# A change to a kernel

A Trainium2 kernel in raw Bass. Each change is traced through the code before it is run; then its result is given, and at the end why.

## The inputs

From the reference program:

~~~python
D_MODEL = 1024
BATCH = 1
SEQ = 512
DEPTH = 1
CHUNK = 64
N_META = 16
N_PAD = CHUNK - N_META
EPS = 1e-6
SSD_EXPAND = 2
SSD_D_INNER = SSD_EXPAND * D_MODEL
SSD_HEAD_DIM = 64
SSD_N_HEADS = SSD_D_INNER // SSD_HEAD_DIM
SSD_N_GROUPS = 8
SSD_HEADS_PER_GROUP = SSD_N_HEADS // SSD_N_GROUPS
SSD_D_STATE = 128
SSD_CONV_W = 4
SSD_CONV_DIM = SSD_D_INNER + 2 * SSD_N_GROUPS * SSD_D_STATE
SC_WIDTH = D_MODEL
SC_CONV_W = 3
N_BRANCH = 2
PEER_HEADS = 8
PEER_N_KEYS = 128
PEER_N_EXPERTS = PEER_N_KEYS * PEER_N_KEYS
PEER_D_KEY = 256
PEER_HALF = PEER_D_KEY // 2
PEER_TOPK = 16
PEER_BLOCK = CHUNK
PROJ_SIZES = (
    SSD_D_INNER,
    SSD_D_INNER,
    SSD_N_GROUPS * SSD_D_STATE,
    SSD_N_GROUPS * SSD_D_STATE,
    SSD_N_HEADS,
    SC_WIDTH,
    SC_WIDTH,
    SC_WIDTH,
    N_BRANCH * D_MODEL,
)
PROJ_TOTAL = sum(PROJ_SIZES)
MIX_WIDTH = D_MODEL
ATTN_WIDTH = MIX_WIDTH // 2
N_HEADS = 8
HEAD_DIM = ATTN_WIDTH // N_HEADS
POOL_WIDTH = MIX_WIDTH - ATTN_WIDTH
def setup_inputs(seed=0):
    out = dict(first_inputs(seed))
    for name, value in second_inputs(seed + 1).items():
        if name != "x":
            out[name + "_2"] = value
    return out
def setup_inputs(seed=0):
    import zlib
    import numpy as np
    out = dict(_drawn_inputs(seed))
    spreads = {}
    factors = {'ssd_conv_b': 3.663, 'ssd_d': 12.163, 'ssd_norm': 3.027, 'ln_ffn': 3.686}
    for name, (base, spread) in spreads.items():
        noise = np.random.default_rng([zlib.crc32(name.encode()), seed]).standard_normal(out[name].shape)
        drawn = base * np.exp(spread * noise) if base else spread * noise
        out[name] = __import__('jax').numpy.asarray(drawn.astype(out[name].dtype))
    for name, factor in factors.items():
        out[name] = (out[name] * factor).astype(out[name].dtype)
    return out
~~~

## The kernel

This version passes the check below. Parts that the changes do not touch are left out, as marked.

~~~python
import itertools
from contextlib import ExitStack
import numpy as np
import concourse.bass as bass
from concourse import mybir
F32 = mybir.dt.float32
U32 = mybir.dt.uint32
ALU = mybir.AluOpType
ACT = mybir.ActivationFunctionType
AX = mybir.AxisListType
MUL, ADD, SUB = ALU.mult, ALU.add, ALU.subtract
T = 512
NT = 4
META = 16
WSLOT = 2304
G = 8
# ... lines 17 to 30 left out
SCANS = ((0, 1), (1, 4))
GROUPS = ((0, 1), (1, 2), (2, 4))
SECOND = (("attend", 0, 2), ("attend", 2, 3), ("feed", 0, 3), ("attend", 3, 4), ("feed", 3, 4), ("out", 3, 4))
VPE = (1, 2)
VW = 1.5
SX = 1.8
# ... lines 37 to 55 left out
class Count:
    def __init__(self, sem):
        self.sem, self.n, self.names, self.counted = sem, 0, {}, False
    def up(self, *name):
        self.n += 1
        if name:
            self.names[name] = self.n
        return self.sem, 1
    def mark(self, *name):
        self.names[name] = self.n
    def at(self, *name):
        return self.sem, self.names[name] if self.counted else 1
    def last(self):
        return self.sem, self.n
    def value(self, n):
        return self.sem, n
class Waits:
    def __init__(self, e):
        self.e, self.had = e, {}
    def wait_ge(self, sem, n):
        if n > self.had.get(sem.name, 0):
            self.had[sem.name] = n
            self.e.wait_ge(sem, n)
# ... lines 79 to 82 left out
class Plan:
    def __init__(self):
        self.units, self.bank, self.slot, self.loads = [], {}, {}, []
# ... lines 86 to 89 left out
        self.use = [None] * 8
        self.p = self.v = 0.0
        self.stage = None
    def add(self, *u, p=0.0, v=0.0):
        self.units.append(u)
        self.p += p
        self.v += v
    def take(self, key, which, emptied):
        i = self.rings[which][self.turn[which] % len(self.rings[which])]
        self.turn[which] += 1
        self.hold(key, i, emptied)
    def hold(self, key, i, emptied):
        self.bank[key] = (i, self.use[i])
        self.use[i] = emptied
    def load(self, key, src, n, emptied, place=None):
# ... lines 105 to 109 left out
        old = held[k - n_] if k >= n_ else ("dve", "h2e", NT - 1) if place == "last" else None
# ... lines 111 to 114 left out
def group(t0, t1):
    nt = t1 - t0
    m0 = META if t0 == 0 else 0
    chunks = ([(0, 16, None)] if m0 else []) + [(m0 + 128 * c, 128, c) for c in range(nt)]
    return nt, m0, m0 + 128 * nt, 128 * nt, chunks
def first_column(q, back):
    return max(0, group(*SCANS[q])[1] - back)
def scan_of(s):
    return 1 if s else 0
def columns_of(s):
    t0, t1 = GROUPS[s]
    first = t0 - SCANS[scan_of(s)][0]
    return t1 - t0, 128 * (t1 - t0), 128 * first, first
def before_chunk(q, g, c):
    n = len(group(*SCANS[q])[4])
    if c >= 2:
        return g, c - 2
    return (g - 1, c + 2 * ((n - 1 - c) // 2)) if g else None
# ... lines 133 to 136 left out
def merge(pl, *streams):
    live = [[0.0, s, *x] for *x, s in ((y[1], y[2] if len(y) > 2 else 1.0, y[0]) for y in streams) if s is not None]
    while live:
        one = min(live, key=lambda x: x[0])
        p, v = pl.p, pl.v
        if next(one[1], None) is None:
            live.remove(one)
            continue
        one[0] += max(pl.p - p, pl.v - v) * one[3] + one[2]
        yield True
def until(word, step):
    for x in step:
# ... lines 149 to 151 left out
def plan_turn(pl, tag, cols):
# ... lines 153 to 155 left out
    for s in range(len(cols)):
        for half in range(2):
            pl.take(("turn", tag, s, half), ("two", "five")[half] if tag == ("ch", 1) else "lo",
# ... lines 159 to 161 left out
def plan_scan(pl, A, q, t0, t1):
    nt, m0, n, nr, chunks = group(t0, t1)
    nc_ = len(chunks)
    pl.add("phase", ("mixer", q))
    pl.stage = ("mixer", q, 0)
    yield from plan_turn(pl, ("mix", q), list(range(nt)) + ([1] if m0 else []))
# ... lines 168 to 170 left out
    else:
        pl.take(("dt", q), "lo", ("dve", "dt", q))
    pl.add("dt", q, p=nc_ * mmc(64))
    yield True
    def steps():
        pl.add("steps", q, v=2.0)
    def decay():
        if q:
            pl.hold(("cum", q), 7, ("act", "decay", q))
# ... lines 180 to 188 stand in the diff
                pl.load(("wsc", q, j, 0), A["wsc"][j, :, 0:2048], 2048, ("pe", "sprod", q, j, 1))
            elif s_ == 0:
                pl.load(("wsc", q, j, 1), A["wsc"][j, :, 2048:3072], 1024, ("pe", "sprod", q, j, 0))
            pl.take(("sprod", q, j, s_), "lo", {2: ("act", "keepx", q, j), 1: ("dve", "times", q, j),
                                                0: ("dve", "short", q, j)}[s_])
# ... lines 194 to 197 left out
    def group_units(g):
        def product(s_):
            if s_ % 2 == 0:
                pl.load(("wg", q, g, s_ // 2), A["wg"][g, s_ // 2], 2048, ("pe", "prod", q, g, s_ + 1))
            pl.take(("prod", q, g, s_), "lo", ("act", "xin", q, g, s_))
            pl.add("prod", q, g, s_, p=mmc(n))
        def zproduct(half):
            if half == 0:
                pl.load(("wg", q, g, 2), A["wg"][g, 2], 2048, ("pe", "zprod", q, g, (nt - 1) // 2))
            pl.take(("zprod", q, g, half), "lo", ("act", "z", q, g, half))
# ... lines 208 to 214 left out
    def pipeline(units, begin):
        for k in range(len(units) + 2):
            for lag in range(3):
                if 0 <= k - lag < len(units) and units[k - lag][lag] is not None:
                    units[k - lag][lag]()
            if k in begin:
# ... lines 221 to 242 stand in the diff
        def across(c):
            col, w_, k = chunks[c]
            pl.take(("outer", q, g, c), "hi", ("dve", "state", q, g, c))
            pl.add("outer", q, g, c, p=256 / 600.0)
            if k is not None:
                yield True
                pl.take(("y", q, g, c), "hi", ("dve", "yin", q, g, c))
                pl.add("y", q, g, c, p=(256 + 256 + 256) / 600.0)
                yield True
            pl.add("state", q, g, c, v=vc(256) * (3 if k is not None else 1))
# ... lines 253 to 261 stand in the diff
            if c:
                yield from across(c - 1)
    for step in range(G + 1):
        if step == 1:
            yield "clear"
        if q:
            pl.stage = ("mixer", q, step)
        lead = (group_units(step) if step < G else []) + (short_units(step - 1) if step else [])
        if step == G:
# ... lines 271 to 277 stand in the diff
    if q < 2:
        pl.stage = ("late", q)
        pl.add("ynorm", q, 1, v=nt * vc(256))
    def gate_products(j):
        pl.load(("wgate", q, j), A["wgate"][j], 2048, ("pe", "oprod", q, j, 1))
        pl.take(("oprod", q, j, 0), "hi", ("act", "gates", q, j))
# ... lines 284 to 289 left out
    for j in range(AHEAD_GATES[q] - 1):
        yield from gate_products(j)
    if q == 2:
        yield "gated"
    for i in range(4 * nt):
        pl.take(("yturn", q, i), "lo", ("act", "yturn", q, i))
        pl.add("yturn", q, i, p=0.48)
        yield True
    yield from gate_products(AHEAD_GATES[q] - 1)
    pl.stage = ("sum", q)
    for j in range(8):
        if j >= AHEAD_GATES[q]:
            yield from gate_products(j)
        pl.take(("oprod", q, j, 2), "lo", ("dve", "mg", q, j))
# ... lines 304 to 312 left out
    for hf in range(2):
        for part in range(2):
            pl.load(("wo", q, hf, part), A["wo"][hf, part], 2048, ("pe", "wo", q, hf, part, nt - 1))
            for t in range(nt):
                if part == 0:
                    pl.take(("wo", q, hf, t), "lo", ("dve", "wo", q, hf, t))
                pl.add("wo", q, hf, part, t, p=mmc(512, 4), v=part * vc(512))
                yield True
def plan_choose(pl, A, q, t0, t1, done):
    nt = t1 - t0
# ... lines 323 to 325 left out
        pl.stage = ("query", q)
    if q == 0:
        pl.rings.update(lo=(0, 1, 2), hi=(3, 4, 5))
    yield from plan_turn(pl, ("ch", q), range(nt))
# ... lines 330 to 374 left out
def plan_attend(pl, A, t0, t1):
    nt = t1 - t0
    nr = 128 * nt
    pl.add("phase", ("attend", t0))
    pl.stage = ("attend", t0)
# ... lines 380 to 398 left out
    def decay(hs):
# ... lines 400 to 402 left out
    def value(part, t):
# ... lines 404 to 458 left out
    pl.stage = ("heads", t0)
# ... lines 460 to 486 left out
    pl.stage = ("wout", t0)
# ... lines 488 to 494 left out
def plan_feed(pl, A, t0, t1, outs=()):
    nt = t1 - t0
    nr = 128 * nt
    pl.add("phase", ("feed", t0))
    pl.stage = ("feed", t0)
# ... lines 500 to 526 left out
        pl.stage = ("feed", t0, j // 6)
# ... lines 528 to 550 left out
        pl.stage = ("down", t0, hf)
# ... lines 552 to 607 left out
def make_plan(A):
# ... lines 609 to 613 left out
    def main(pl):
        scan = [plan_scan(pl, A, q, t0, t1) for q, (t0, t1) in enumerate(SCANS)]
# ... lines 616 to 622 left out
        pl.rings.update(lo=(0, 1), hi=(3, 4))
        yield from until("normed", choose[1])
        pl.stage = ("query", 1)
        yield from until("gated", sums[2])
        yield from until("scored0", choose[1])
        pl.stage = ("top", 1)
        yield from until("chosen", choose[1])
        pl.stage = ("late", 2)
        yield from merge(pl, (choose[1], 0.001), (sums[2], CY))
        pl.rings.update(lo=(0, 1, 2), hi=(3, 4, 5))
        yield from choose[2]
        for what, t0, t1 in SECOND:
# ... lines 635 to 642 left out
            elif what == "feed":
                yield from plan_feed(pl, A, t0, t1, [(a, b) for w_, a, b in SECOND if w_ == "feed" and b <= t0])
            else:
                yield from plan_out(pl, A, t0, t1)
# ... lines 647 to 656 left out
    pl = Plan()
    rows = plan_experts(pl)
    given, waits_for = 0, next(rows)
    def more():
        nonlocal given, waits_for
        if waits_for is not None and waits_for not in done:
# ... lines 663 to 669 left out
        elif x is not None:
            given += x
        return x is not None
    due, spent = 0.0, {}
    for r, stage, cost in costs(pl):
# ... lines 675 to 681 left out
        due += sum(n * max(0.0, min(spent[stage], i + 1) - max(begun, i)) for i, n in enumerate(parts))
# ... lines 683 to 686 left out
def build(nc, A, out):
    with ExitStack() as ctx:
        sem = lambda n: ctx.enter_context(nc.semaphore(n))
        sbx = lambda cx, n, s, d=F32: cx.enter_context(nc.sbuf_tensor(n, s, d))
        sb = lambda n, s, d=F32: sbx(ctx, n, s, d)
        pe, act, dve = Count(sem("pe_done")), Count(sem("act_done")), Count(sem("dve_done"))
        counts = {"pe": pe, "act": act, "dve": dve}
        landed = [sem(f"weights_landed{i}") for i in range(NW + 7)]
        gathered = [sem(f"rows_landed{i}") for i in range(NR)]
        stored = [sem(f"stored{t}") for t in range(NT)]
# ... lines 697 to 702 stand in the diff
        W = {k: vec[:, a:b] for k, (a, b) in VEC.items()}
        ident, ut, sl, neg, ones = C["ident"], C["ut"], C["sl"], C["neg"], C["ones"]
        h2 = sb("h2", [128, NT, 1024])
        wdt = sb("wdt", [128, 256])
        wsm = sb("wsm", [128, 64])
# ... lines 708 to 726 left out
        st = sb("st", [128, G, 256])
# ... lines 728 to 730 left out
        bank = [ctx.enter_context(nc.psum_tensor(f"ps{i}", [128, 512], F32)) for i in range(6)]
# ... lines 732 to 734 left out
        M, S, CH, AT, FD = {}, {}, {}, {}, {}
# ... lines 736 to 749 left out
        def scan_parts(q):
            nt, m0, n, nr, chunks = group(*SCANS[q])
            nc_ = len(chunks)
# ... lines 753 to 755 left out
            for i in range(2):
                parts += [(f"xdt{i}", [128, 256]), (f"xw{i}", [128, 256]), (f"btm{i}", [128, 128])]
                parts += [(f"sla{i}", [128, 4, 128]), (f"cbm{i}", [128, 128]), (f"mt{i}", [128, 4, 128])]
            parts += [(k, [128, nc_, 32]) for k in ("dt", "av", "ea", "et")]
            turns_ = [(f"dD{i}", [128, 2, 128]) for i in range(2)]
            return wide_, parts, turns_, [("ac", [128, nc_, 32])], [("te", [128, nc_, 32])]
# ... lines 762 to 776 left out
        with ExitStack() as pm:
# ... lines 778 to 785 left out
            wide_, parts, turns_, ac, te = scan_parts(0)
            o = lay(m, arena, 0, [("yh", [128, 8, 256]), ("uT", [128, 8, 144]), ("scT", [128, 8, 128])])
            o = lay(m, arena, o, wide_ + parts + turns_ + ac + te)
            lay(m, arena, o - 512, [(f"sp{i}", [128, 64]) for i in range(3)])
            o = lay(S[0], arena, o, sum_parts(0) + [("mg", [128, 8, 128])])
            m = M[1] = {}
            wide_, parts, turns_, ac, te = scan_parts(1)
            after = lay(m, arena, 0, [("yh", [128, 8, 768]), ("scT", [128, 8, 384]), ("uT", [128, 8, 384])])
            aside = ("dt", "av", "ea", "et", "cbm1")
# ... lines 795 to 797 left out
            lay(m, wT, 0, ac)
# ... lines 799 to 822 left out
        with ExitStack() as pk:
# ... lines 824 to 830 left out
            for what, t0, t1 in SECOND:
                nt = t1 - t0
                nr = 128 * nt
                with ExitStack() as pa:
# ... lines 835 to 845 left out
                        if ("at", t0) in PLAIN:
                            m["rb"] = sbx(pa, f"rba_{t0}", [128, 128])
                    else:
                        m = FD[t0] = {}
                        m["hT"] = sbx(pa, f"hT2_{t0}", [128, 8, nr]) if t0 else fh
# ... lines 851 to 856 stand in the diff
                t0, t1 = SCANS[q]
                nt, m0, n, nr, chunks = group(t0, t1)
                rows = [(h2[:, t0 + t, :], 128, m0 + 128 * t, x_in[t0 + t]) for t in range(nt)]
                if m0:
                    rows.append((xm, 16, 0, meta_in))
                return rows, M[q]["uT"], W["lnmix"], sm[:, 40 + t0:40 + t0 + nt] if q else sm[:, 8:8 + len(rows)]
# ... lines 863 to 885 left out
        def y_norms(q, part):
            nt, nr, off, first = columns_of(q)
            g = slice(0, 7) if part == 0 else slice(7, 8)
            return [x[:, :, g] for x in [M[scan_of(q)]["ss"][:, first:first + nt, :]] + [S[q][f"rs{i}"] for i in range(3)]]
        def past(t):
            return lf[:, 0, :] if t == 1 else lfs[:]
        def diag_of(tag):
            if tag == ("ch", 1):
                return CH[1]["diag"]
            return M[1]["tmpx0"] if tag == ("mix", 1) else diag
        def up_of(t0, j):
            return AT[t0][f"up{j % 2}" if f"up{j % 2}" in AT[t0] else "up0"]
        def yh_of(q, c, g):
            return M[q]["yh"][:, g, 256 * c:256 * c + 256]
        pl = make_plan(A)
# ... lines 901 to 907 left out
        job_of = {u: i for i, u in enumerate(jobs)}
        consumers = ("dot", "vrow", "rows")
        narrow = NR0 + sum(4 if u[0] == "rows" else 1 for u in pl.units[:pl.units.index(("chosen", 1, 1, PIECES[1] - 1))]
                           if u[0] in consumers)
        slots, user, slot_of, before_of, value_of = [7, 8, 9, 10, 5, 6, 0, 1, 2, 3, 4], {}, [], [], []
        for i in range(len(jobs)):
# ... lines 914 to 919 left out
            value_of.append(16 if user.get(s) is None else value_of[user[s]] + 16)
            user[s] = i
        def sync(e):
# ... lines 923 to 930 left out
            for u in pl.units:
                if u[0] == "load":
# ... lines 933 to 938 left out
                    slot, value = pl.slot[key]
# ... lines 940 to 946 left out
        def gpsimd(e):
            w = Waits(e)
            def gather(i):
# ... lines 950 to 958 left out
                if before_of[i] is not None:
                    old = jobs[before_of[i]]
                    w.wait_ge(*(pe.at("rows", *old[1:3]) if old[0] == "row" else dve.at(*old)))
# ... lines 962 to 968 left out
            w.wait_ge(*pe.at("turn", ("mix", 0), SCANS[0][1]))
# ... lines 970 to 985 left out
        def tensor(e):
            w = Waits(e)
            def mm(o, l, r, start, stop):
                return e.matmul(o, l, r, start=start, stop=stop, skip_group_check=True)
            def ps(*key):
                i, before = pl.bank[key]
                if before is not None:
                    w.wait_ge(*counts[before[0]].at(*before[1:]))
                return bank[i]
            def weights(*key):
                slot, value = pl.slot[key]
                w.wait_ge(landed[slot], value)
                return wr[slot]
            for u in pl.units:
# ... lines 1000 to 1002 left out
                elif kind == "turn":
# ... lines 1004 to 1006 left out
                    if tag == ("mix", 0) and s == 0:
                        b = ps("turn", tag, s, 0)
# ... lines 1009 to 1011 left out
                    if tag in IDLE:
                        b = ps("turn", tag, s, 0)
                        for _ in range(IDLE[tag]):
                            mm(b[:, 0:128], ident, ident, True, True)
                    if tag in PLAIN:
                        for half in range(2):
                            b = ps("turn", tag, s, half)
# ... lines 1019 to 1031 left out
                    for half in range(2):
                        b = ps("turn", tag, s, half)
# ... lines 1034 to 1040 left out
                elif kind == "spread":
                    tag = u[1]
                    b = ps(*u)
# ... lines 1044 to 1046 left out
                elif kind == "dt":
                    q = u[1]
                    m = M[q]
                    nt, m0, n, nr, chunks = group(*SCANS[q])
                    b = ps("dt", q)
                    w.wait_ge(wdt_in, 16)
                    w.wait_ge(*act.at("turned", ("mix", q)))
                    for c, (col, w_, _) in enumerate(chunks):
# ... lines 1055 to 1058 left out
                elif kind == "decay":
                    q = u[1]
                    m = M[q]
                    nt, m0, n, nr, chunks = group(*SCANS[q])
                    b = ps("cum", q)
# ... lines 1064 to 1069 stand in the diff
                elif kind == "prod":
                    _, q, g, s_ = u
                    m = M[q]
                    n = group(*SCANS[q])[2]
                    wt = weights("wg", q, g, s_ // 2)
                    so = 1024 * (s_ % 2)
                    b = ps(*u)
# ... lines 1077 to 1081 left out
                elif kind == "zprod":
                    _, q, g, half = u
                    m = M[q]
                    nt, m0, n, nr, chunks = group(*SCANS[q])
                    wt = weights("wg", q, g, 2)
                    b = ps(*u)
# ... lines 1088 to 1093 left out
                elif kind == "sprod":
                    _, q, j, s_ = u
                    m = M[q]
                    nt, m0, n, nr, chunks = group(*SCANS[q])
# ... lines 1098 to 1100 left out
                    b = ps(*u)
# ... lines 1102 to 1105 left out
                elif kind == "back":
                    _, q, g, c = u
                    col, w_, _ = group(*SCANS[q])[4][c]
                    xg = M[q][f"xc{g % 2}"]
                    b = ps(*u)
                    w.wait_ge(*act.at("xc", q, g, 3))
# ... lines 1112 to 1122 stand in the diff
                    xg = M[q][f"xc{g % 2}"]
                    b = ps(*u)
                    mm(b[:, 0:128], xg[:, 2, col:col + 128], xg[:, 3, col:col + 128], True, True
                       ).then_inc(*pe.up(*u))
                elif kind == "outer":
                    _, q, g, c = u
                    m = M[q]
                    col, w_, _ = group(*SCANS[q])[4][c]
                    b = ps(*u)
# ... lines 1132 to 1134 left out
                elif kind == "y":
                    _, q, g, c = u
                    m = M[q]
                    col, w_, k = group(*SCANS[q])[4][c]
                    xg, dg = m[f"xc{g % 2}"], m[f"dD{g % 2}"]
                    b = ps(*u)
# ... lines 1141 to 1143 left out
                    w.wait_ge(*dve.at("mt", q, g, c))
                    w.wait_ge(*act.at("xdt", q, g, c))
                    for h in range(4):
                        mm(b[:, 64 * h:64 * h + 64], m[f"mt{c % 2}"][:, h, :], m[f"xdt{c % 2}"][:, 64 * h:64 * h + 64],
                           False, False)
                    if c or q:
                        w.wait_ge(*(dve.at("state", q, g, c - 1) if c else
                                    dve.at("state", q - 1, g, len(group(*SCANS[q - 1])[4]) - 1)))
                    mm(b[:, 256:512], xg[:, 3, col:col + 128], st[:, g, :], False, True).then_inc(*pe.up(*u))
                    pe.mark("scanned", q, g)
                elif kind == "yturn":
# ... lines 1155 to 1157 left out
                    b = ps(*u)
# ... lines 1159 to 1165 left out
                elif kind == "oprod":
                    _, q, j, k = u
                    nt, nr, off, first = columns_of(q)
                    m = M[scan_of(q)]
                    wt = weights("wgate", q, j) if k < 2 else weights("wso", q, j, k)
                    base = 1024 if k == 1 else 0
                    if k < 2:
                        src, off = m["uT"], off + group(*SCANS[scan_of(q)])[1]
                    else:
                        src, off = (S[q]["ynT"], 0) if k == 2 else (m["scT"], off)
                    b = bank[pl.bank["oprod", q, j, k - 1][0]] if k % 2 else ps(*u)
# ... lines 1177 to 1404 left out
        def scalar(e):
# ... lines 1406 to 1414 left out
            def softplus(e_, w_, l, *tag):
                w.wait_ge(*dve.at("negabs", *tag))
                e.activation(e_, l, ACT.Exp).then_inc(*act.up("sp_exp", *tag))
# ... lines 1418 to 1428 left out
            for u in pl.units:
# ... lines 1430 to 1433 left out
                elif kind == "norm":
# ... lines 1435 to 1439 left out
                    if normed is not None:
                        w.wait_ge(*dve.at("rsqrt", normed))
                    normed = tag
                    for s, (src, w_, col, landed_) in enumerate(rows):
                        if landed_ is not None:
# ... lines 1445 to 1452 left out
                elif kind == "turn":
# ... lines 1454 to 1459 left out
                    for half in range(2):
                        b = bank[pl.bank["turn", tag, s, half][0]]
                        w.wait_ge(*pe.at("turn", tag, s, half))
                        for k in range(4):
                            kk = 4 * half + k
                            e.activation(dst[:, kk, col:col + w_], b[:, 128 * k:128 * k + w_], ACT.Copy,
                                         scale=gv[:, kk:kk + 1]).then_inc(*act.up("turn", tag, s, half))
# ... lines 1467 to 1477 left out
                elif kind == "steps":
                    q = u[1]
                    m = M[q]
                    if q == 0:
                        e.activation(aneg[:], W["alog"], ACT.Exp).then_inc(*act.up("aexp"))
                    softplus(*[m[f"sp{i}"][:] for i in range(3)], "dt", q)
                elif kind == "decay":
                    q = u[1]
# ... lines 1486 to 1491 stand in the diff
                        e.activation(m["te"][0:w_, c, :], m["te"][0:w_, c, :], ACT.Exp).then_inc(*act.up())
                        e.activation(m["et"][:, c, :], b[:, 256 + 32 * c:288 + 32 * c], ACT.Exp
                                     ).then_inc(*act.up("decay", q))
                elif kind == "conv":
                    _, q, g, s_ = u
                    m = M[q]
                    n = group(*SCANS[q])[2]
                    x, tx = m[f"xp{xp_of[u]}"], m[f"tmpx{s_ % 2}"]
                    b = bank[pl.bank["prod", q, g, s_][0]]
                    if xp_from[u] is not None:
                        w.wait_ge(*dve.at(*xp_from[u]))
                    if q == 0:
                        e.activation(x[:, 0:3], C["zero"], ACT.Copy).then_inc(*act.up())
                    else:
                        w.wait_ge(*act.at("hist", q - 1, g, s_))
                        e.activation(x[:, 0:3], hist[:, 4 * g + s_, :], ACT.Copy).then_inc(*act.up())
                    w.wait_ge(*pe.at("prod", q, g, s_))
                    c0, c1 = (first_column(q, 3), first_column(q, 0)) if s_ == 3 else (0, 0)
                    e.activation(x[:, 3 + c0:3 + n], b[:, c0:n], ACT.Copy).then_inc(*act.up("xin", q, g, s_))
                    w.wait_ge(*act.last())
                    e.activation(hist[:, 4 * g + s_, :], x[:, n:n + 3], ACT.Copy).then_inc(*act.up("hist", q, g, s_))
# ... lines 1513 to 1515 left out
                    e.activation(tx[:, c1:n], x[:, c1:n], ACT.Copy, scale=W["convw"][:, q4:q4 + 1]
                                 ).then_inc(*act.up("tap", q, g, s_))
                elif kind == "smooth":
                    _, q, g, s_ = u
                    xg = M[q][f"xc{g % 2}"][:, s_, first_column(q, 0) if s_ == 3 else 0:]
                    w.wait_ge(*dve.at("conv", q, g, s_))
                    e.activation(xg, xg, ACT.Silu,
                                 bias=W["convb"][:, 4 * g + s_:4 * g + s_ + 1]).then_inc(*act.up("xc", q, g, s_))
                elif kind == "zkeep":
                    _, q, g, half = u
                    m = M[q]
                    nt = group(*SCANS[q])[0]
# ... lines 1528 to 1535 left out
                    if half == 0:
                        for j in range(2):
                            e.activation(m[f"dD{g % 2}"][:, j, :], ident, ACT.Copy,
                                         scale=W["dskip"][:, 2 * g + j:2 * g + j + 1]).then_inc(*act.up("dD", q, g))
                elif kind == "keepx":
                    _, q, j = u
                    n = group(*SCANS[q])[2]
                    b = bank[pl.bank["sprod", q, j, 2][0]]
                    w.wait_ge(*pe.at("sprod", q, j, 2))
                    if j:
# ... lines 1546 to 1564 stand in the diff
                    col, w_, k = group(*SCANS[q])[4][c]
                    b = bank[pl.bank["back", q, g, c][0]]
                    w.wait_ge(*pe.at("back", q, g, c))
                    old = before_chunk(q, g, c)
                    if old is not None:
                        w.wait_ge(*pe.at("outer" if group(*SCANS[q])[4][old[1]][2] is None else "y", q, *old))
                    e.activation(m[f"btm{c % 2}"][0:w_, :], b[0:w_, 256:384], ACT.Copy).then_inc(*act.up())
                    for h in range(4):
                        e.activation(m[f"xdt{c % 2}"][0:w_, 64 * h:64 * h + 64], b[0:w_, 64 * h:64 * h + 64], ACT.Copy,
                                     scale=m["dt"][0:w_, c, 4 * g + h:4 * g + h + 1]
                                     ).then_inc(*act.up("xdt", q, g, c))
# ... lines 1576 to 1588 stand in the diff
                    k = group(*SCANS[q])[4][c][2]
                    if k is not None:
                        b = bank[pl.bank["y", q, g, c][0]]
                        w.wait_ge(*pe.at("y", q, g, c))
                        for h in range(4):
                            e.activation(st[:, g, 64 * h:64 * h + 64], st[:, g, 64 * h:64 * h + 64], ACT.Copy,
                                         scale=m["et"][:, c, 4 * g + h:4 * g + h + 1]).then_inc(*act.up("stscale", *u))
# ... lines 1596 to 1598 left out
                        for h in range(4):
                            e.activation(yc[:, 64 * h:64 * h + 64], b[:, 256 + 64 * h:320 + 64 * h], ACT.Copy,
                                         scale=m["ea"][:, c, 4 * g + h:4 * g + h + 1]).then_inc(*act.up("yoff", *u))
                elif kind == "yss":
                    _, q, g, c = u
                    m = M[q]
                    k = group(*SCANS[q])[4][c][2]
# ... lines 1606 to 1615 left out
                elif kind == "yturn":
# ... lines 1617 to 1625 left out
                    for j in range(per * i, per * i + per):
                        o = nr * (j - per * i)
                        e.activation(S[q]["ynT"][:, j, :], b[:, o:o + nr], ACT.Copy, scale=W["normg"][:, j:j + 1]
# ... lines 1629 to 1642 left out
                elif kind == "query":
# ... lines 1644 to 1649 left out
                    e.activation(CH[q][f"q_sb{h % 2}"].rearrange("p a b -> p (a b)"), b[:, 0:2 * nr], ACT.Copy
                                 ).then_inc(*act.up("query", q, h))
                elif kind == "score":
# ... lines 1653 to 1656 left out
                    e.activation(CH[q]["s_sb"][:, 2 * h:2 * h + 2, :].rearrange("p a b -> p (a b)"), b[:, 0:2 * nr],
                                 ACT.Copy).then_inc(*act.up("score", q, h))
                elif kind == "chosen" and u[3] == PIECES[u[1]] - 1:
                    _, q, t, piece = u
                    w.wait_ge(*dve.at("softin", t))
                    e.activation(gate[:, t, :], gate[:, t, :], ACT.Exp).then_inc(*act.up("softexp", t))
# ... lines 1663 to 1681 left out
                elif kind == "val" and u[2]:
# ... lines 1683 to 1685 left out
                    if ("at", t0) in PLAIN:
                        w.wait_ge(*dve.at("diag", ("at", t0), 0))
                        e.activation(vt[:, t0 + t, :], b[:], ACT.Copy, scale=se[:, 9:10]).then_inc(*act.up("val", t0, t))
                    else:
                        e.activation(vt[:, t0 + t, :], b[:], ACT.Copy).then_inc(*act.up("val", t0, t))
# ... lines 1691 to 1709 left out
                elif kind == "texp":
# ... lines 1711 to 1718 left out
                    e.activation(AT[t0][f"pT{h % deep}"][:, 0:kn], b[:, 0:kn], ACT.Copy).then_inc(*act.up("texp", t, h))
                elif kind == "aturn":
# ... lines 1721 to 1724 left out
                    e.activation(AT[t0]["mx"][:, 0:4, 128 * (t - t0):128 * (t - t0) + 128],
                                 b[:].rearrange("p (k e) -> p k e", k=4), ACT.Copy).then_inc(*act.up("aturn", t))
# ... lines 1727 to 1769 left out
                elif kind == "index":
# ... lines 1771 to 1773 left out
                    e.activation(eidxT[:, t, :], b[:, 0:128], ACT.Copy).then_inc(*act.up("index", t))
                elif kind == "wturn":
                    t = u[1]
                    w.wait_ge(*dve.at("dot", t, 127))
                    before = max((x for x in VPE if x < t), default=None)
                    if t and t - 1 not in VPE:
                        w.wait_ge(*dve.at("vrow", t - 1, 127))
                    if before is not None:
                        w.wait_ge(*pe.at("wturn", before))
# ... lines 1783 to 1787 left out
                elif kind == "rows":
                    _, t, k = u
                    if k % 4 == 0:
                        r = k // 4
                        for z in ((0, 1) if r == 0 else (r + 1,) if r < 7 else ()):
                            w.wait_ge(*dve.at("wzset"))
                            w.wait_ge(*act.at("wturn", t))
                            before = max((x for x in VPE if x < t), default=None)
                            if z > 1 or before is not None:
                                w.wait_ge(*pe.at("rows", *((t, 4 * z - 5) if z > 1 else (before, 27 + 4 * z))))
# ... lines 1798 to 1813 left out
            e.activation(sm[:, 32:33], sm[:, 33:34], ACT.Copy).then_inc(*act.up("kept"))
        def vector(e):
# ... lines 1816 to 1871 left out
            def top16(parts):
                k = [dve.n] * len(parts)
                for step in range(5):
                    r = 0 if step < 3 else 8
                    for i, (v16, i16, x) in enumerate(parts):
                        v8, i8 = v16[:, r:r + 8], i16[:, r:r + 8]
                        w.wait_ge(*dve.value(k[i]))
# ... lines 1879 to 1885 left out
            for u in pl.units:
# ... lines 1887 to 1916 left out
                elif kind == "steps":
                    q = u[1]
                    m = M[q]
                    nt, m0, n, nr, chunks = group(*SCANS[q])
                    dt, av, te, ac = m["dt"], m["av"], m["te"], m["ac"]
# ... lines 1922 to 1928 left out
                    for c, (col, w_, _) in enumerate(chunks):
                        w.wait_ge(*pe.at("dt", q, len(chunks) - 1))
# ... lines 1931 to 1934 left out
                    e.tensor_copy(flat(dt), flat(av)).then_inc(*dve.up())
                    then()
                    e.tensor_tensor(av[:], dt[:], bmid(aneg[:], len(chunks)), MUL).then_inc(*dve.up("av", q))
                elif kind == "decay":
                    q = u[1]
                    te, ac = M[q]["te"], M[q]["ac"]
                    chunks = group(*SCANS[q])[4]
                    b = bank[pl.bank["cum", q][0]]
                    w.wait_ge(*pe.at("cum", q))
                    for c, (col, w_, _) in enumerate(chunks):
                        e.tensor_copy(ac[0:w_, c, :], b[0:w_, 32 * c:32 * c + 32]).then_inc(*dve.up())
                    then()
                    for c, (col, w_, _) in enumerate(chunks):
                        e.tensor_tensor(te[0:w_, c, :], b[0:w_, 256 + 32 * c:288 + 32 * c], ac[0:w_, c, :], SUB
                                        ).then_inc(*dve.up("te", q))
                elif kind == "conv":
                    _, q, g, s_ = u
                    m = M[q]
                    n = group(*SCANS[q])[2]
# ... lines 1954 to 1965 left out
                elif kind == "times":
                    _, q, j = u
                    m = M[q]
                    nt, m0, n, nr, chunks = group(*SCANS[q])
# ... lines 1970 to 1989 left out
                elif kind == "short":
                    _, q, j = u
                    m = M[q]
                    nr = group(*SCANS[q])[3]
# ... lines 1994 to 1997 left out
                elif kind == "xdt":
                    _, q, g, c = u
                    m = M[q]
                    col, w_, k = group(*SCANS[q])[4][c]
                    w.wait_ge(*act.at("xdt", q, g, c))
                    w.wait_ge(*act.at("decay", q))
                    old = before_chunk(q, g, c)
                    if old is not None:
                        w.wait_ge(*pe.at("outer", q, *old))
                    e.tensor_tensor(m[f"xw{c % 2}"][0:w_, :].rearrange("p (h e) -> p h e", h=4),
                                    m[f"xdt{c % 2}"][0:w_, :].rearrange("p (h e) -> p h e", h=4),
                                    b3(m["te"][0:w_, c, 4 * g:4 * g + 4], 64), MUL).then_inc(*dve.up("xw", q, g, c))
                elif kind == "cb":
                    _, q, g, c = u
# ... lines 2012 to 2017 stand in the diff
                    then()
                    e.tensor_tensor(m[f"mt{c % 2}"], m[f"mt{c % 2}"], bmid(m[f"cbm{c % 2}"], 4), MUL
                                    ).then_inc(*dve.up("mt", q, g, c))
                elif kind == "state":
                    _, q, g, c = u
                    m = M[q]
                    k = group(*SCANS[q])[4][c][2]
                    b2 = bank[pl.bank["outer", q, g, c][0]]
                    w.wait_ge(*pe.at("outer", q, g, c))
                    if k is None:
# ... lines 2028 to 2038 left out
                elif kind == "ynorm":
# ... lines 2040 to 2045 left out
                    for c in range(nt):
                        yv = M[scan_of(q)]["yh"][:, g0:g0 + gn, 256 * (first + c):256 * (first + c) + 256]
# ... lines 2048 to 2160 left out
                elif kind == "qk" and ("at", u[1]) in PLAIN:
# ... lines 2162 to 2165 left out
                    w.wait_ge(*dve.at("spread", ("at", t0)))
# ... lines 2167 to 2172 left out
                elif kind == "pool":
# ... lines 2174 to 2190 left out
                        e.tensor_copy(up[:, 16:16 + nr], b[:, 0:nr]).then_inc(*dve.up("up", t0, j))
# ... lines 2192 to 2201 left out
                    av = wb[(j + 1) % 2]
# ... lines 2203 to 2299 left out
                    e.tensor_copy((AT if tag[0] == "at" else FD)[tag[1]]["rb"][:], bank[pl.bank[u][0]][:, 0:128]
                                  ).then_inc(*dve.up(*u))
# ... lines 2302 to 2307 left out
                elif kind == "fT":
# ... lines 2309 to 2312 left out
                    if ("fd", t0) in PLAIN:
                        b0 = bank[pl.bank["gu", t0, j, 0][0]]
                        w.wait_ge(*pe.at("gu", t0, j, 0))
                        w.wait_ge(*dve.at("spread", ("fd", t0)))
# ... lines 2317 to 2331 left out
                elif kind == "out":
                    t0 = u[1]
                    nt = FD[t0]["hT"].shape[2] // 128
                    slot, value = pl.slot["fing", t0]
                    if t0 == NT - 1:
                        w.wait_ge(*act.at("half squares", ("out", t0)))
                        w.wait_ge(landed[slot], value)
# ... lines 2339 to 2350 left out
                    w.wait_ge(landed[slot], value)
# ... lines 2352 to 2447 left out
        for u in pl.units:
            if u[0] in ("conv", "times"):
# ... lines 2450 to 2452 left out
                if len(mine) > 2:
                    old = mine[-3]
# ... lines 2455 to 2535 left out
def kernel(**inputs):
# ... lines 2537 to 2540 left out
    A = {k: nc.dram_tensor("in_" + k, a.shape, F32, kind="ExternalInput").ap() for k, a in arrays.items()}
# ... lines 2542 to 2545 left out
~~~

## The check

Each version is built for the chip and then run in the instruction-level simulator with its race detector on. The run must end, and the outputs must be finite and agree with the reference within bounds. A version can fail by a data race, a semaphore race, a deadlock, NaN or inf, wrong values, a read of memory that it has not written, or a refusal by the build. The simulator fills memory that was never written with NaN and refuses most reads of bytes that still belong to an earlier tile.

## Change 1, to the kernel above

~~~diff
--- before.py
+++ after.py
@@ -180,9 +180,12 @@
         else:
             pl.take(("cum", q), "lo", ("act", "decay", q))
         pl.add("decay", q, p=nc_ * 0.1, v=0.5)
-    def first_slopes():
-        for c in range(2):
-            pl.add("slopes", q, 0, c)
+    def first_spreads():
+        for i in range(2):
+            spread(i)
+    def spread(i):
+        if i < nt * G:
+            pl.add("cumspread", q, i // nt, nc_ - nt + i % nt)
     def short_units(j):
         def product(s_):
             if s_ == 2:
@@ -221,22 +224,16 @@
                 begin[k]()
             yield True
     def scan(g):
-        def slopes(c):
-            if c < nc_ and chunks[c][2] is not None:
-                pl.add("slopes", q, g, c)
         def inside(c):
             col, w_, k = chunks[c]
             pl.take(("back", q, g, c), "hi", ("act", "xdt", q, g, c))
             pl.add("back", q, g, c, p=0.36)
             yield True
-            if k is not None:
-                pl.take(("seg", q, g, c), "hi", ("act", "seg", q, g, c))
-                pl.add("seg", q, g, c, p=512 / 600.0)
             pl.add("xdt", q, g, c, v=vc(256))
             yield True
             if k is not None:
                 pl.add("expseg", q, g, c)
-                slopes(c + 2)
+                spread(nt * g + c - (nc_ - nt) + 2)
                 pl.take(("cb", q, g, c), "hi", ("dve", "cbm", q, g, c))
                 pl.add("cb", q, g, c, p=128 / 600.0, v=vc(128) + vc(512))
                 yield True
@@ -253,9 +250,6 @@
             if k is not None:
                 yield True
                 pl.add("yss", q, g, c)
-        if g or not q:
-            slopes(0)
-            slopes(1)
         for c in range(nc_ + 1):
             if c < nc_:
                 yield from inside(c)
@@ -271,7 +265,7 @@
             pl.add("ynorm", q, 0, v=vc(1792))
         if step == 1 and q == 0:
             pl.add("xnorm")
-        yield from merge(pl, (pipeline(lead, {} if step else {1: steps, 3: decay, 5: first_slopes} if q else {1: steps, 3: decay}), 0.001), (scan(step - 1) if step else None, SX))
+        yield from merge(pl, (pipeline(lead, {} if step else {1: steps, 3: decay, 5: first_spreads}), 0.001), (scan(step - 1) if step else None, SX))
     pl.add("phase", ("scanned", q))
 def plan_sum(pl, A, q):
     nt, nr, off, first = columns_of(q)
@@ -697,6 +691,8 @@
         x_in = [sem(f"x_landed{t}") for t in range(NT)]
         meta_in, con_in, vec_in, wdt_in = sem("meta_landed"), sem("con_landed"), sem("vec_landed"), sem("wdt_landed")
         wpl_in, wsm_in = sem("wpl_landed"), sem("wsm_landed")
+        cum_kept, cum_spread = sem("cum_kept"), [sem(f"cum_spread{i}") for i in range(2)]
+        cum_rows = [nc.dram_tensor(f"cum_rows{q}", (b - a, 32 * 128), F32, kind="Internal").ap() for q, (a, b) in enumerate(SCANS)]
         con = sb("con", [128, NCON])
         vec = sb("vec", [128, NVEC])
         C = {k: con[:, a:b] for k, (a, b) in CON.items()}
@@ -851,6 +847,11 @@
                         m["fT"] = sbx(pa, f"fT_{t0}", [128, 22, nr])
                         if ("fd", t0) in PLAIN:
                             m["rb"] = sbx(pa, f"rbf_{t0}", [128, 128])
+        def spread_of(q, g, c):
+            nt = SCANS[q][1] - SCANS[q][0]
+            i = nt * g + c - (len(group(*SCANS[q])[4]) - nt)
+            before = sum(G * (b - a) // 2 for a, b in SCANS[:q])
+            return i, i % 2, 16 * (before + i // 2 + 1)
         def turn_args(tag):
             kind, q = tag
             if kind == "mix":
@@ -1064,6 +1065,7 @@
                     w.wait_ge(*dve.at("av", q))
                     for c, (col, w_, _) in enumerate(chunks):
                         mm(b[0:w_, 32 * c:32 * c + 32], ut[0:w_, 0:w_], m["av"][0:w_, c, :], True, True)
+                    mm(b[0:32 * nt, 384:512], m["av"][:, len(chunks) - nt:, :].rearrange("p c h -> p (c h)"), ut, True, True)
                     for c, (col, w_, _) in enumerate(chunks):
                         x = mm(b[:, 256 + 32 * c:288 + 32 * c], ones[0:w_, :], m["av"][0:w_, c, :], True, True)
                     x.then_inc(*pe.up("cum", q))
@@ -1112,11 +1114,6 @@
                     for s_ in range(3):
                         x = e.transpose(b[0:w_, 128 * s_:128 * s_ + 128], xg[:, s_, col:col + w_], ident)
                     x.then_inc(*pe.up(*u))
-                elif kind == "seg":
-                    _, q, g, c = u
-                    b = ps(*u)
-                    w.wait_ge(*act.at("slopes", q, g, c))
-                    mm(b[:], sl, M[q][f"sla{c % 2}"].rearrange("p a b -> p (a b)"), True, True).then_inc(*pe.up(*u))
                 elif kind == "cb":
                     _, q, g, c = u
                     col = group(*SCANS[q])[4][c][0]
@@ -1486,6 +1483,12 @@
                     m = M[q]
                     chunks = group(*SCANS[q])[4]
                     b = bank[pl.bank["cum", q][0]]
+                    nt = SCANS[q][1] - SCANS[q][0]
+                    w.wait_ge(*pe.at("cum", q))
+                    e.activation(m["cbm0"][0:32 * nt, :], b[0:32 * nt, 384:512], ACT.Copy).then_inc(*act.up("cumrows", q))
+                    w.wait_ge(*act.at("cumrows", q))
+                    e.dma_start(cum_rows[q].rearrange("c (h i) -> (c h) i", h=32), m["cbm0"][0:32 * nt, :]
+                                ).then_inc(cum_kept, 16)
                     w.wait_ge(*dve.at("te", q))
                     for c, (col, w_, _) in enumerate(chunks):
                         e.activation(m["ea"][0:w_, c, :], m["ac"][0:w_, c, :], ACT.Exp).then_inc(*act.up())
@@ -1546,19 +1549,16 @@
                         w.wait_ge(*dve.at("short", q, j - 1))
                     c0 = first_column(q, 2)
                     e.activation(M[q]["tmpy"][:, c0:n], b[:, c0:n], ACT.Copy).then_inc(*act.up(*u))
-                elif kind == "slopes":
+                elif kind == "cumspread":
                     _, q, g, c = u
-                    m = M[q]
-                    w.wait_ge(*dve.at("av", q))
-                    old = before_chunk(q, g, c)
-                    if old is not None and group(*SCANS[q])[4][old[1]][2] is not None:
-                        w.wait_ge(*pe.at("seg", q, *old))
-                    elif c == 0:
-                        w.wait_ge(*act.at("decay", q))
-                    for h in range(4):
-                        e.activation(m[f"sla{c % 2}"][:, h, :], ut, ACT.Copy,
-                                     scale=m["av"][:, c, 4 * g + h:4 * g + h + 1]
-                                     ).then_inc(*act.up("slopes", q, g, c))
+                    i, k, _ = spread_of(q, g, c)
+                    nt = SCANS[q][1] - SCANS[q][0]
+                    w.wait_ge(cum_kept, 16 * (q + 1))
+                    if i > 1:
+                        w.wait_ge(*act.at("seg", q, (i - 2) // nt, c - i % nt + (i - 2) % nt))
+                    e.dma_start(M[q][f"sla{k}"].rearrange("p a b -> p (a b)"),
+                                cum_rows[q][i % nt, 512 * g:512 * g + 512].partition_broadcast(128)
+                                ).then_inc(cum_spread[k], 16)
                 elif kind == "xdt":
                     _, q, g, c = u
                     m = M[q]
@@ -1576,13 +1576,19 @@
                 elif kind == "expseg":
                     _, q, g, c = u
                     m = M[q]
-                    b = bank[pl.bank["seg", q, g, c][0]]
-                    w.wait_ge(*pe.at("seg", q, g, c))
+                    _, k, value = spread_of(q, g, c)
+                    fall = m[f"sla{k}"]
+                    w.wait_ge(*act.at("decay", q))
+                    w.wait_ge(cum_spread[k], value)
+                    for h in range(4):
+                        e.activation(fall[:, h, :], fall[:, h, :], ACT.Relu, scale=-1.0,
+                                     bias=m["ac"][:, c, 4 * g + h:4 * g + h + 1]).then_inc(*act.up("fall", q, g, c))
                     old = before_chunk(q, g, c)
                     if old is not None and group(*SCANS[q])[4][old[1]][2] is not None:
                         w.wait_ge(*pe.at("y", q, *old))
-                    e.activation(m[f"mt{c % 2}"].rearrange("p a b -> p (a b)"), b[:], ACT.Exp
-                                 ).then_inc(*act.up("seg", q, g, c))
+                    w.wait_ge(*act.at("fall", q, g, c))
+                    e.activation(m[f"mt{c % 2}"].rearrange("p a b -> p (a b)"), fall.rearrange("p a b -> p (a b)"), ACT.Exp,
+                                 scale=-1.0).then_inc(*act.up("seg", q, g, c))
                 elif kind == "state":
                     _, q, g, c = u
                     m = M[q]
@@ -2012,6 +2018,7 @@
                     m = M[q]
                     b = bank[pl.bank["cb", q, g, c][0]]
                     w.wait_ge(*pe.at("cb", q, g, c))
+                    w.wait_ge(cum_kept, 16 * (q + 1))
                     then()
                     e.tensor_tensor(m[f"cbm{c % 2}"], b[:, 0:128], ut, MUL).then_inc(*dve.up("cbm", q, g, c))
                     w.wait_ge(*act.at("seg", q, g, c))
~~~

### Trace

1. The hunks in order.
- `first_slopes` becomes `first_spreads`; `spread(i)` adds unit `cumspread` for `i < nt * G`.
- `scan`: the `seg` bank take in ring "hi" and the `slopes` units go; `spread(... + 2)` follows `expseg`.
- The group-start `slopes(0)`, `slopes(1)` go.
- `first_spreads` stands at pipeline index 5 for both q.
- New semaphores `cum_kept`, `cum_spread0/1`; DRAM tensors `cum_rows0` (1, 4096), `cum_rows1` (3, 4096).
- `spread_of` gives index, buffer and wait value.
- PE `decay`: one more matmul into `b[0:32*nt, 384:512]` of the `cum` bank.
- PE `seg` is removed.
- ACT `decay`: PSUM copy into `cbm0`, then a DMA to `cum_rows[q]`, incrementing `cum_kept`.
- ACT `slopes` becomes a broadcast DMA into `sla{k}`.
- ACT `expseg`: Relu in place on `sla{k}`, then Exp into `mt`.
- DVE `cb` waits on `cum_kept`.

2. Indices. For q=0: nt=1, nc_=2, real chunk c=1, i=g, 8 spreads. For q=1: nt=3, nc_=3, i=3g+c, 24 spreads. `first_spreads` issues i=0 and 1, and `expseg` i issues i+2. For q=0, g=0 gives `spread(2)`, g=5 gives `spread(7)`, and g=6 and 7 are dropped by `i < nt * G`. For q=1, i=21 issues 23, the last one. Each spread is issued once.

3. Wait values. For q=0, `before` is 0: i=0,1 give 16, i=2,3 give 32, i=6,7 give 64. For q=1, `before = 8*1//2 = 4`: i=0 gives 80, i=23 gives 16*(4+11+1)=256. Each semaphore took 4 DMAs in q=0, which is 64, so 80 is the next value. Can two DMAs be in flight on `cum_spread[k]`? Spread i waits `act.at("seg", q, (i - 2) // nt, ...)`. For q=1, i=4 (g=1, c=1) this names g=0, c=1-1+2=2, which is index 2. For q=0, i=2 it names (0, 1), index 0. That Exp came after the `cum_spread` wait of i-2, so one DMA per semaphore is in flight within a scan. The first spreads of q=1 follow the waits for 64 in ACT's stream, provided scan 0 precedes them in the plan; those lines are left out.

4. `cum_kept` gets 16 per scan. The q=1 increment is issued by ACT after ACT itself waited for 16 in the q=0 spreads. DVE's q=0 wait for 16 belongs to `cb` units, whose results ACT's later q=0 `state` work consumes through PE `y`. The values 16 and 32 each have one meaning.

5. The new matmul. lhsT is `av[:, 1:, :]`, shape [128, 32], for q=0 and [128, 96] for q=1; the slice is contiguous, so the rearrange is valid. The rhs is `ut`, [128, 128]. The output is [32*nt, 128] with out[(c h), i] = sum over p of av[p,c,h]*ut[p,i], the transpose of the existing cumulative sum. Columns 384:512 are clear of 0:96 and 256:352. Every matmul here has start and stop set, and the Trainium skill's page "PSUM — Partial Sum Buffer" says such a flag clears written-bits and leaves the data. `av` of the real chunks covers 128 partitions and is guarded by `dve.at("av", q)`. The increment sits on the last matmul, and matmuls complete in program order, so `pe.at("cum", q)` covers the new one.

6. The new ACT read of the `cum` bank. The added lines are `w.wait_ge(*pe.at("cum", q))` and then `e.activation(m["cbm0"][0:32 * nt, :], b[0:32 * nt, 384:512], ACT.Copy)`. They stand before `w.wait_ge(*dve.at("te", q))`. The DVE `decay` unit waits only `pe.at("cum", q)` and then runs `e.tensor_copy(ac[0:w_, c, :], b[0:w_, 32 * c:32 * c + 32])` and the subtraction reading `b[0:w_, 256 + 32 * c:...]`. Does anything order ACT's read against those DVE reads? Both engines are released by the same PE increment. DVE's `then()` has its body left out; the printed DVE unit has no wait on `act.at("cumrows", q)`, a name the diff creates and only ACT waits on. ACT waits for `te` only after its copy. In the passing code ACT's only read of this bank, into `et`, came after the `te` wait, which kept the engines apart.

7. Do the footprints collide? For q=0, ACT reads partitions 0:32, quadrant 0. DVE reads partitions 0:16 for c=0 and 0:128 for c=1, so both touch quadrant 0. For q=1, bank 7, ACT reads quadrants 0 to 2 and DVE reads all four. The columns are disjoint, but the same PSUM page states that two engines on one bank and quadrant collide, read against read included and at different addresses too, with wrong data returned. This is an unordered pair in one bank, present on every schedule from the q=0 `decay` on.

8. `cbm0` as staging. ACT writes it, waits `cumrows`, then issues the DMA, so the DMA source is complete. DVE's later write `cbm{c % 2}` waits `cum_kept`, closing the overwrite. In q=0 only c=1 runs `cb`, so `cbm0` has no other user there. Earlier users of the arena bytes of q=1 are in left-out lines.

9. DRAM. `cum_rows[q]` viewed as (c h) i is [32*nt, 128] and is written whole. Row `i % nt`, columns 512g to 512g+512, hold heads 4g to 4g+3; the last slice ends at 4096. The read waits `cum_kept`. Both DMAs are plain fp32 copies from the ACT queue, and a repeated source is allowed.

10. `expseg`. `fall[p,h,i]` holds cum[i]; Relu gives max(0, ac[p] - cum[i]) and Exp gives exp(cum[i] - cum[p]) for i at or after p, and 1 elsewhere. `cbm` is multiplied by `ut`, which masks the rest, so values are finite and match the old form. The bias `ac` is written by DVE before `te`, and `act.at("decay", q)` follows the `te` wait. The `fall` wait orders Relu before Exp, and `pe.at("y", ...)` still guards `mt`.

11. Removed waits. The old `slopes` had `elif c == 0: w.wait_ge(*act.at("decay", q))`. The new spreads with i of 0 and 1 wait only `cum_kept`. If `sla0` or `sla1` shares bytes with something ACT's `decay` still uses, that DMA could overlap it; the layout lines are left out. Dropping `seg` shifts the "hi" ring, but `take` records each previous user, and `act.up("seg")` keeps its name. No new wait names a unit later in the plan, so no cycle appears.

12. Weighing. Counts, indices and arithmetic close. The fault in steps 6 and 7 is certain from printed lines and is met first, at the q=0 `decay`: ACT and DVE read the `cum` bank with nothing between them. The lost wait of step 11 is only possible and comes later. The forecast is a data race in the form of a PSUM bank conflict.

Verdict before the run: it fails with a data race (chance of passing: 17 in 100).

### Result

The version failed with a data race.

~~~text
PsumBankConflict: PSUM bank conflict (core 0): DVE READ(ps1) and the earlier Activation READ(ps1) both use PSUM bank 1, partitions 0-31, and nothing orders them: the earlier instruction is Activation instruction #38 and engine DVE is only synchronized with Activation instructions through #36.
Prior Instruction I-10245 : ACT Activation wait:S[pe_done]>=11 out=[dt.float32@arena_set+7921:[[18144, 32], [1, 128]]] in=[dt.float32@ps1_set+384:[[512, 32], [1, 128]], 0, 1, 0] func=ActivationFunctionType.Copy  update:S[act_done]++1
Current Instruction I-4604 : DVE TensorCopy wait:S[pe_done]>=11 out=[dt.float32@arena_set+11121:[[18144, 16], [1, 32]]] in=[dt.float32@ps1_set:[[512, 16], [1, 32]]]  update:S[dve_done]++1
~~~

## Trying a fix

Steps 6 and 7 found it. The message's bank 1, partitions 0-31, is the q=0 `cum` bank: Activation instruction #38 reads `ps1+384` and DVE copies from `ps1`, both on `pe_done` >= 11, with DVE synchronized only through #36. ACT's copy must follow `dve.at("te", q)`, in both scans.

~~~diff
--- before.py
+++ after.py
@@ -1486,4 +1486,5 @@
                     nt = SCANS[q][1] - SCANS[q][0]
                     w.wait_ge(*pe.at("cum", q))
+                    w.wait_ge(*dve.at("te", q))
                     e.activation(m["cbm0"][0:32 * nt, :], b[0:32 * nt, 384:512], ACT.Copy).then_inc(*act.up("cumrows", q))
                     w.wait_ge(*act.at("cumrows", q))
~~~

The `te` increment follows every DVE read of the `cum` bank, so ACT's copy and its later `et` reads come after them; DVE's `decay` waits for nothing from this copy, so no cycle appears. `cum_kept` now also implies `te`. The remaining risk is the q=1 layout: `cbm0` and `sla` are written earlier than before, over arena bytes whose former users stand in left-out lines. Chance of passing: 77 in 100.

The patched version passed the check.

The run confirms the added `te` wait; the patched version was not run on a chip. It cures the fault: ACT's copy follows DVE's reads, and no more is given up than starting copy and DMA beside them. The forecast's "`cbm0` and `sla` are written earlier than before" needs a limit: q=1's first `sla` writes keep their place in the plan, since `first_slopes` already stood at index 5, and they lose only the wait on `act.at("decay", q)`. Its layout risk was a guess at left-out lines.

## Why change 1 failed

The deciding rule comes from the Trainium skill, page "PSUM — Partial Sum Buffer": two engines on one bank and quadrant collide, read against read and disjoint columns included.

The DVE lines stand in the passing kernel too. There ACT's printed read of the bank, into `et`, came after `w.wait_ge(*dve.at("te", q))`. A chip would be harmed when the reads overlap: the page reports `PSUM_COLLISION` and wrong data for colliding readers.

The trace in hindsight. The forecast before the first run was right, and steps 6 and 7 decided it. Steps 3, 6, 8 and 11 rested partly on left-out lines: scan order, the body of `then()`, arena users and layout. The message settles step 6.

Step 11's lost wait on `act.at("decay", q)` is still absent in the patched version, which passed, so that doubt, with those of steps 3 and 8, closes for the simulator only.

To carry over. When a change adds an access to a PSUM bank and quadrant that another engine also uses, list each engine's waits and check that the two accesses are ordered, directly or through another engine; two waits for the same matmul do not order them. Disjoint columns and read-only access do not separate them within one bank and quadrant.
